# A change to a kernel

A Trainium2 kernel in raw Bass for eight cores. Each change is traced through the code before it is run; then its result is given, and at the end why.

## The inputs

From the reference program:

~~~python
D_MODEL = 1024
BATCH = 8
SEQ = 2048
DEPTH = 1
CHUNK = 64
SSD_HEADS = 16
SSD_HEAD_DIM = 64
SSD_INNER = SSD_HEADS * SSD_HEAD_DIM
SSD_GROUPS = 2
SSD_STATE = 128
SSD_CONV = 4
SSD_SCAN_CHUNK = CHUNK
CONV_DIM = SSD_INNER + 2 * SSD_GROUPS * SSD_STATE
SB_HEADS = 16
SB_HEAD_DIM = 64
SB_INNER = SB_HEADS * SB_HEAD_DIM
SB_BLOCK = 128
N_BRANCH = 2
IN_SIZES = (SSD_INNER, CONV_DIM, SSD_HEADS, SB_INNER, SB_INNER, SB_INNER, SB_INNER, N_BRANCH * D_MODEL)
IN_COLS = sum(IN_SIZES)
EPS = 1e-6
def setup_inputs(seed: int = 0) -> dict:
    key = jax.random.key(seed)
    ks = jax.random.split(key, 16)
    f32 = jnp.float32
    x = jax.random.normal(ks[0], (BATCH, SEQ, D_MODEL), f32)
    norm_pre = 1.0 + 0.05 * jax.random.normal(ks[1], (DEPTH, D_MODEL), f32)
    w_in = jax.random.normal(ks[2], (DEPTH, D_MODEL, IN_COLS), f32) * D_MODEL ** -0.5
    b_gate = 0.02 * jax.random.normal(ks[3], (DEPTH, N_BRANCH * D_MODEL), f32)
    conv_w = jax.random.normal(ks[4], (DEPTH, SSD_CONV, CONV_DIM), f32) * SSD_CONV ** -0.5
    conv_b = 0.02 * jax.random.normal(ks[5], (DEPTH, CONV_DIM), f32)
    u = jax.random.uniform(ks[6], (DEPTH, SSD_HEADS), f32)
    dt0 = jnp.exp(u * (math.log(0.1) - math.log(0.001)) + math.log(0.001))
    dt_bias = dt0 + jnp.log(-jnp.expm1(-dt0))
    a_log = jnp.log(jax.random.uniform(ks[7], (DEPTH, SSD_HEADS), f32, 1.0, 16.0))
    d_skip = 1.0 + 0.05 * jax.random.normal(ks[8], (DEPTH, SSD_HEADS), f32)
    ssd_norm = 1.0 + 0.05 * jax.random.normal(ks[9], (DEPTH, SSD_INNER), f32)
    w_ssd_proj = jax.random.normal(ks[10], (DEPTH, SSD_INNER, D_MODEL), f32) * SSD_INNER ** -0.5
    w_sb_proj = jax.random.normal(ks[11], (DEPTH, SB_INNER, D_MODEL), f32) * SB_INNER ** -0.5
    w_out = jax.random.normal(ks[12], (DEPTH, D_MODEL, D_MODEL), f32) * D_MODEL ** -0.5
    norm_post = 1.0 + 0.05 * jax.random.normal(ks[13], (DEPTH, D_MODEL), f32)
    return {"x": x, "norm_pre": norm_pre, "w_in": w_in, "b_gate": b_gate,
            "conv_w": conv_w, "conv_b": conv_b, "dt_bias": dt_bias, "a_log": a_log,
            "d_skip": d_skip, "ssd_norm": ssd_norm, "w_ssd_proj": w_ssd_proj,
            "w_sb_proj": w_sb_proj, "w_out": w_out, "norm_post": norm_post}
~~~

## The kernel

This version passes the check below. Parts that the changes do not touch are left out, as marked.

~~~python
import numpy as np
import concourse.bass as bass
import concourse.mybir as mybir
from concourse.bass_utils import run_bass_kernel_spmd
F32 = mybir.dt.float32
BF16 = mybir.dt.bfloat16
AF = mybir.ActivationFunctionType
ALU = mybir.AluOpType
L = 2048
D = 1024
NT = 16
EPS = 1e-6
C_ZSSD, C_XBC, C_DT, C_Q, C_K, C_V, C_ZSB, C_G = 0, 1024, 2560, 2576, 3600, 4624, 5648, 6672
NCONST = 6
(CI_ID, CI_LE, CI_GT, CI_ONES, CI_NEGGE, CI_MASKM) = range(6)
NXB = 8
NSLOT = 20
NWT = 6
NSZ = 20
GS = [slice(0, 512), slice(512, 1024)]
def make_consts():
    a = np.arange(128)
    ident = (a[:, None] == a[None, :]).astype(np.float32)
    le = (a[:, None] <= a[None, :]).astype(np.float32)
    gt = (a[:, None] > a[None, :]).astype(np.float32)
    ones = np.ones((128, 128), np.float32)
    negge = -(a[:, None] >= a[None, :]).astype(np.float32)
    maskm = np.where(a[:, None] >= a[None, :], 0.0, 3.0e38).astype(np.float32)
    return np.concatenate([ident, le, gt, ones, negge, maskm], axis=1)
def make_fold():
    k, c, j = np.arange(128)[:, None, None], np.arange(16)[None, :, None], np.arange(32)[None, None, :]
    f = (j < c) | ((j == c) & (k == 127))
    return f.astype(np.float32).reshape(128, 512)
class Sig:
    def __init__(self, nc, name, table):
        self.h = nc.alloc_semaphore(name)
        self.known = table.get(name, {})
        self.made = {}
        self.n = 0
    def up(self, key, by=1):
        self.n += by
        self.made[key] = self.n
        return self.h, by
    def at(self, key):
        return self.h, (self.known[key] if self.known else 1)
class Emptied:
    def __init__(self, a, v):
        self.a, self.v = a, v
    def at(self, key):
        return self.a.at(key) if key in self.a.known else self.v.at(key)
class Lane:
    def __init__(self, e):
        self.e = e
        self.passed = {}
    def wait_ge(self, h, v):
        if self.passed.get(id(h), 0) < v:
            self.passed[id(h)] = v
            self.e.wait_ge(h, v)
class Unit:
    def __init__(self, kind, m, x, g, kd):
        self.kind, self.m, self.x, self.g, self.kd = kind, m, x, g, kd
        self.n = 16 if kind == "v" else 8
        self.cost = 256 if kind == "v" else 512
        self.bank = None
        self.closes = False
        self.key = ("u", kind, x, g, kd)
class Step:
    def __init__(self):
        self.ph, self.first, self.grp = 0, False, []
        self.drain, self.micro_a, self.micro_f = [], [], []
        self.bg_a, self.bg_c, self.bg_f = [], [], []
        self.need_qk, self.need_post = {}, {}
        self.mask_a, self.mask_b, self.mask_e = [], [], []
        self.posts, self.folds = [], []
        self.zload = []
def plan_items():
    items = []
    for qt in range(4):
        items += [("qk", 2 * qt), ("v", qt), ("qk", 2 * qt + 1)]
    return items
def plan_attention():
    P = Step()
    items = plan_items()
    units = []
    for m, (kind, x) in enumerate(items):
        if kind == "v":
            us = [Unit("v", m, x, t, 0) for t in range(NT - 2, -1, -2)]
        else:
            us = [Unit("qk", m, x, g, kd) for g in (3, 2, 1, 0) for kd in range(2)]
        us[-1].closes = True
        units += us
    order = []
    for qt in range(4):
        order += [2 * qt] * 16 + [2 * qt + 1] * 8
    zunits = [Unit("z", u, j, g, 0) for u, (j, g) in enumerate([(j, g) for g in (2, 3) for j in range(4)])]
    done = {}
    free = [5, 6, 7]
    pos = dict(u=0, c=0, z=0, zc=0, credit=0, z0=False, z1=False)
    bank = {}
    def one(seq, u, c):
        if c == 0:
            u.bank = free.pop(0)
        if seq and seq[-1][0] is u:
            seq[-1] = (u, seq[-1][1], c + 1)
        else:
            seq.append((u, c, c + 1))
        if c + 1 == u.n:
            free.append(u.bank)
    def bg_one(seq):
        u = units[pos["u"]]
        one(seq, u, pos["c"])
        pos["c"] += 1
        if pos["c"] == u.n:
            done[(u.kind, u.x, u.g, u.kd)] = 1
            pos["u"] += 1
            pos["c"] = 0
        return u.cost
    def bg_step(seq, cur, budget):
        pos["credit"] += budget
        while pos["credit"] > 0:
            k = pos["u"]
            if k == len(units) and cur == 7 and pos["z0"]:
                if pos["z"] == len(zunits):
                    pos["credit"] = 0
                    return
                u = zunits[pos["z"]]
                one(seq, u, pos["zc"])
                pos["zc"] += 1
                if pos["zc"] == u.n:
                    pos["z"] += 1
                    pos["zc"] = 0
                pos["credit"] -= u.cost
                continue
            if not (pos["c"] or (k < len(units) and order[k] < cur + 2)):
                pos["credit"] = 0
                return
            pos["credit"] -= bg_one(seq)
    def need(seq, key):
        while key not in done:
            bg_one(seq)
    P.pre, P.pre2 = [], []
    need(P.pre, ("qk", 0, 0, 1))
    need(P.pre, ("v", 0, 8, 0))
    need(P.pre2, ("v", 0, 4, 0))
    def ssd_lists(c):
        pre = [[("sub", c, 0)], [("sub", c, 1)], [("lim", c, 0)], [("lim", c, 1)]]
        sp = [[("scores", c, 0)], [("mscf", c, 0)], [("yoff", c, 0)], [("yoffm", c, 0)], [("yoff", c, 1), ("xwf", c, 0)],
              [("yoffm", c, 1)], [("yinit", c, 0)], [("state", c, 0)], [("statea", c, 0)], [("state", c, 1), ("yinit", c, 1)],
              [("statea", c, 1)], [("yadd", c, 0)], [("yadd", c, 1), ("nextload", c, 0)]]
        if c == 0:
            sp = [[], [], [], [], [], [], [], [("scores", 0, 0)], [("mscf", 0, 0)], [("xwf", 0, 0)], [("yinit", 0, 0)],
                  [("state", 0, 0)], [("statea", 0, 0)], [("state", 0, 1), ("yinit", 0, 1)], [("statea", 0, 1)],
                  [("nextload", 0, 0)]] + pre
        else:
            sp = [[("ev", c - 1, 0)]] + sp + pre
        ex = [[], [("expo", c, 0)], [("expo", c, 1), ("attn", c, 0)], [("attn", c, 1), ("diag", c, 0)],
              [("diaga", c, 0), ("diag", c, 1)], [("diaga", c, 1), ("gate", c, 0), ("nextseg", c, 0)],
              [("sq", c, 0), ("gate", c, 1), ("prevb", c, 0)], [("sq", c, 1), ("prevb", c, 1)],
              [("norm", c, 0), ("norm", c, 1)], [("tr", c, 0)]]
        return sp, ex
    takes = {"scores": "sc", "yoff": "yo", "state": "st", "diag": "dg", "tr": "tr"}
    gives = {"mscf": "sc", "yoffm": "yo", "statea": "st", "diaga": "dg", "ev": "tr"}
    def idle(n, c):
        return (n in ("yoff", "yoffm", "yadd") and c == 0) or (n in ("xwf", "state", "statea", "prevb", "nextload", "nextseg") and c == NT - 1)
    def run_micro(seq, m):
        used = False
        for n, c, g in m:
            if idle(n, c):
                continue
            if n in takes:
                bank[(takes[n], c, g)] = free.pop(0)
                used = True
            if n in gives:
                free.append(bank[(gives[n], c, g)])
            seq.append((n, c, g))
        return used
    tasks, groups = [], []
    for hp in range(8):
        for Qs in ((3, 0), (2, 1)):
            blocks = []
            base = 0
            for u, Q in enumerate(Qs):
                nblk = 4 * Q + 4
                for idx in range(nblk):
                    c = nblk - 1 - idx
                    i = c - 4 * Q
                    blocks.append(dict(hp=hp, Q=Q, u=u, idx=idx, c=c, i=i, q0=max(i, 0) * 128, slot=base + c, n_blocks=nblk,
                                       part=int(nblk > 8 and c < 8), closes=c == 0 or (nblk > 8 and c == 8)))
                base += nblk
            for ph in range(2):
                tl = [dict(T, ph=ph) for T in blocks]
                tasks += tl
                st_ = 2 if ph else 1
                for k_ in range(0, len(tl), st_):
                    groups.append(tl[k_:k_ + st_])
    slot_prev, wt_prev = {}, {}
    for n, T in enumerate(tasks):
        T["n"] = n
    for n, T in enumerate(tasks):
        if T["ph"] == 0:
            T["over"] = slot_prev.get(T["slot"])
        else:
            T["src"] = next(X for X in tasks[n - 1::-1] if X["ph"] == 0 and X["slot"] == T["slot"])
            slot_prev[T["slot"]] = T
            T["wt_over"] = wt_prev.get(n % NWT)
            wt_prev[n % NWT] = T
    P.tasks = tasks
    late, queue, unfolded = [], [], []
    lists = [ssd_lists(c) for c in range(NT)]
    def masks(seq):
        for T in late:
            T["age"] += 1
        while late and late[0]["age"] >= 2 - late[0]["ph"]:
            seq.append(late.pop(0))
    def folds(seq, n, atleast):
        ready = [T for T in unfolded if T["n"] <= n - (3 if T["i"] >= 0 else 2)]
        if len(ready) < atleast and not any(T["closes"] for T in ready):
            return
        for T in ready:
            unfolded.remove(T)
            seq.append(T)
    def room(T, folding, m):
        w = 512 - T["q0"]
        cols = 3 * w - 60
        if folding:
            cols -= 240 + sum(min(280, 532 - X["q0"]) for X in folding)
        for n, c, g in m:
            cols -= {"scores": 280, "yoff": 530, "state": 530, "diag": 600, "tr": 1100}.get(n, 0) if not idle(n, c) else 0
        return cols
    P.steps = []
    ex = []
    for gi in range(len(groups) + 2):
        S = Step()
        P.steps.append(S)
        grp = groups[gi] if gi < len(groups) else []
        prv = groups[gi - 1] if 0 < gi <= len(groups) else []
        ph = grp[0]["ph"] if grp else 0
        first = bool(grp) and (not prv or prv[0]["ph"] != ph)
        S.ph, S.first, S.grp = ph, first, grp
        if first:
            if ph == 0:
                sp, ex = lists.pop(0)
                queue += sp
            else:
                while queue:
                    run_micro(S.drain, queue.pop(0))
                if not lists:
                    ex = ex[1:] + [[("ev", NT - 1, 0)]]
                queue += ex
        if ph == 0:
            for T in grp:
                S.need_qk[T["n"]] = []
                need(S.need_qk[T["n"]], ("qk", T["hp"], T["Q"], 1))
                need(S.need_qk[T["n"]], ("qk", T["hp"], T["c"] // 4, 1))
                folds(S.folds, T["n"], 4)
                unfolded.append(T)
        while first and ph == 1 and late:
            S.mask_a.append(late.pop(0))
        if ph == 1:
            used = run_micro(S.micro_a, queue.pop(0)) if queue else False
            if prv[0]["idx"] == 0 and not prv[0]["u"]:
                bg_step(S.bg_a, grp[0]["hp"], 5 * 512)
            elif first:
                pass
            elif not used:
                bg_step(S.bg_a, grp[0]["hp"], 1024 if grp[1]["q0"] >= 256 or grp[0]["q0"] >= 256 else 512)
        for T in (groups[gi - 2] if gi >= 2 else []):
            if T["ph"] == 1:
                S.posts.append(T)
                S.need_post[T["n"]] = []
                need(S.need_post[T["n"]], ("v", T["hp"] // 2, T["c"] - T["c"] % 2, 0))
        if ph == 1:
            masks(S.mask_b)
            if first:
                S.folds += unfolded
                unfolded.clear()
            for k, T in enumerate(grp):
                S.need_qk[T["n"]] = []
                need(S.need_qk[T["n"]], ("qk", T["hp"], T["Q"], 1))
                need(S.need_qk[T["n"]], ("qk", T["hp"], T["c"] // 4, 1))
                if k == 0 and first:
                    bg_step(S.bg_c, T["hp"], 512)
        if not pos["z0"] and pos["u"] >= len(units) - 16 and not (pos["u"] == len(units) - 16 and pos["c"]):
            pos["z0"] = True
            S.zload.append(0)
        if not pos["z1"] and pos["u"] == len(units):
            pos["z1"] = True
            S.zload.append(1)
        if ph == 0:
            masks(S.mask_e)
        for T in grp:
            T["age"] = 0
            late.append(T)
        if grp and ph == 0:
            m = queue.pop(0) if queue else []
            bg_step(S.bg_f, grp[0]["hp"], room(grp[0], S.folds, m) + (512 if first else 0))
            run_micro(S.micro_f, m)
    P.tail_micro, P.tail_bg = [], []
    while queue:
        run_micro(P.tail_micro, queue.pop(0))
    while pos["z"] < len(zunits):
        u = zunits[pos["z"]]
        one(P.tail_bg, u, pos["zc"])
        pos["zc"] += 1
        if pos["zc"] == u.n:
            pos["z"] += 1
            pos["zc"] = 0
    P.bank, P.units, P.zunits, P.items = bank, units, zunits, items
    P.ends = {}
    for T in tasks:
        P.ends[(T["hp"], T["ph"])] = T["n"]
    P.after_item = {}
    for u in units:
        if u.closes:
            P.after_item[u.m] = u.key
    return P
def plan_front():
    F = Step()
    zt = list(range(NT))
    F.z_at = {}
    for t in range(-1, NT):
        F.z_at[t] = [zt.pop(0) for _ in range(2 if 3 <= t < 5 else 1 if t >= 5 else 0)]
    F.z_rest = zt
    first9 = [(b, g) for b in range(3) for g in range(3)]
    F.proj_at = {}
    for t in range(-1, NT):
        F.proj_at[t] = [first9.pop(0) for _ in range(2 if t >= 13 else 0)]
    F.proj_rest = first9
    zq = [(t, 1) for t in range(NT)]
    F.zq = {}
    for i in range(12):
        F.zq[(i, "a")] = [zq.pop(0) for _ in range(3 if i >= 10 else 0)]
        F.zq[(i, "b")] = [zq.pop(0) for _ in range(1 if 3 <= i + 2 < 12 else 0)]
        F.zq[(i, "c")] = [zq.pop(0) for _ in range(1 if i == 0 else 0)]
    turn = []
    for t in range(-1, NT):
        turn += [(x, 0) for x in F.z_at[t]]
    turn += [(x, 0) for x in F.z_rest]
    for i in range(12):
        for w in "abc":
            turn += F.zq[(i, w)]
    F.z_turn = {z: n for n, z in enumerate(turn)}
    return F
def plan_merge():
    M = Step()
    zunits = [(j, g) for g in (2, 3) for j in range(4)]
    M.zrest = [(0, j, g) for g in (0, 1) for j in range(4)] + [(1, j, g) for g in range(4) for j in range(4)]
    free = list(range(NSZ))
    gq = [[], [], [], []]
    M.place, M.over, M.gates_at, M.raw_at, M.gates_d0 = {}, {}, {}, {}, {}
    user = {}
    def silu(hp, g):
        k = free.pop(0)
        M.place[(hp, g)] = k
        M.over[(hp, g)] = user.get(k)
        gq[g].append((k, hp))
    def gate(g, seq):
        k, hp = gq[g].pop(0)
        user[k] = (hp, g)
        free.append(k)
        seq.append((hp, g))
    nraw = 0
    for n, (i2, j, g) in enumerate(M.zrest):
        silu(4 * i2 + j, g)
        M.gates_at[n] = []
        for g_ in (0, 1):
            while len(gq[g_]) > 2:
                gate(g_, M.gates_at[n])
        M.raw_at[n] = None
        if n >= 8 and nraw < 8:
            j, g = zunits[nraw]
            silu(j, g)
            M.raw_at[n] = (nraw, j, g)
            nraw += 1
    for g in range(4):
        M.gates_d0[g] = []
        while gq[g]:
            gate(g, M.gates_d0[g])
    return M
def program(nc, table):
    def din(name, shape):
        return nc.dram_tensor(name, list(shape), F32, kind="ExternalInput").ap()
    x_d = din("x", [L, D])
    w_in = din("w_in", [D, 8720])
    wssd_d = din("w_ssd_proj", [D, D])
    wsb_d = din("w_sb_proj", [D, D])
    wout_d = din("w_out", [D, D])
    cst_d = din("cst", [128, NCONST * 128])
    npre_d = din("npre_pc", [128, 8])
    npost_d = din("npost_bc", [128, D])
    ssdn_d = din("ssdn_bc", [128, D])
    bgate_d = din("bgate_pc", [128, 16])
    convw_d = din("convw_pc", [128, 48])
    convb_d = din("convb_pc", [128, 12])
    hv_d = din("headvec_bc", [128, 48])
    fold_d = din("fold", [128, 512])
    y_d = nc.dram_tensor("y", [L, D], F32, kind="ExternalOutput").ap()
    cs_dr = nc.dram_tensor("cs_rows", [256, 128], F32).ap()
    sz_dr = nc.dram_tensor("sz_rows", [L, 1024], BF16).ap()
    xs_dr = nc.dram_tensor("xs_rows", [L, 1024], BF16).ap()
    bt_dr = nc.dram_tensor("bt_rows", [L, 256], BF16).ap()
    bc_dr = nc.dram_tensor("bc_feat", [4, 128, L], BF16).ap()
    yn_dr = nc.dram_tensor("yn_feat", [NT, 128, 1024], BF16).ap()
    og_dr = nc.dram_tensor("og_feat", [8, 128, L], BF16).ap()
    w_in_v = w_in.rearrange("(c p) e -> p c e", p=128)
    wssd_v = wssd_d.rearrange("(c p) e -> p c e", p=128)
    wsb_v = wsb_d.rearrange("(c p) e -> p c e", p=128)
    wout_v = wout_d.rearrange("(c p) e -> p c e", p=128)
    F, P, M = plan_front(), plan_attention(), plan_merge()
    bank_of = P.bank
    def sb(name, shape, dt=F32):
        return nc.alloc_sbuf_tensor(name, list(shape), dt)
    cf = sb("cf", [128, NCONST * 128], F32)
    cb = sb("cb", [128, NCONST * 128], BF16)
    def CF(i):
        return cf[:, i * 128:(i + 1) * 128]
    def CB(i):
        return cb[:, i * 128:(i + 1) * 128]
    npre = sb("npre", [128, 8])
    bgate = sb("bgate", [128, 16])
    convw = sb("convw", [128, 48])
    convb = sb("convb", [128, 12])
    hv = sb("hv", [128, 48])
    hT = sb("hT", [128, 8, L], BF16)
    psall = nc.alloc_psum_tensor("ps", [128, 8, 512], F32)
    ps = [psall[:, i, :] for i in range(8)]
    def psbf(i):
        return ps[i].bitcast(BF16)
    wst = [sb("wst%d" % i, [128, 8, 512], BF16) for i in range(2)]
    mhalf = sb("mhalf", [128, 2])
    m0 = (nc.sbuf_base, nc.sbuf_top)
    qT, kT, vtok = [], [], []
    for i in range(2):
        qT.append(sb("qT%d" % i, [128, L], BF16))
        kT.append(sb("kT%d" % i, [128, L], BF16))
        vtok.append(sb("vtok%d" % i, [128, NT, 256], BF16))
    dkeep = sb("dkeep", [128, 2, NT, 16])
    exa = sb("exa", [128, 3, NT, 16])
    fold = sb("fold_c", [128, 16, 32], BF16)
    zraw = [qT[0][:, 1024 * a:1024 * a + 1024].bitcast(F32) for a in range(2)]
    zraw += [kT[0][:, 1024 * a:1024 * a + 1024].bitcast(F32) for a in range(2)]
    zraw += [vtok[0][:, 4 * a:4 * a + 4, :].bitcast(F32).rearrange("p a b -> p (a b)") for a in range(4)]
    mC = (nc.sbuf_base, nc.sbuf_top)
    region = sb("region", [128, 4 * D])
    dts = region[:, 0:1792].rearrange("p (k t h) -> p k t h", k=7, t=NT)
    csT = region[:, 2560:2816].rearrange("p (k l) -> p k l", k=2)
    aneg = region[:, 2816:2832]
    xmore = sb("xmore", [128, (NXB - 4) * D])
    xbuf = [region[:, i * D:(i + 1) * D] for i in range(4)] + [xmore[:, i * D:(i + 1) * D] for i in range(NXB - 4)]
    hb = [sb("hb%d" % i, [128, D], BF16) for i in range(2)]
    junk = sb("junk", [128, D], BF16)
    stat = sb("stat", [128, 2 * NT])
    wz = sb("wz", [128, 8, 1040], BF16)
    xraw = [sb("xraw%d" % i, [128, 3 + L]) for i in range(3)]
    acc = [sb("acc%d" % i, [128, L]) for i in range(2)]
    xcT = [sb("xcT%d" % i, [128, L], BF16) for i in range(2)]
    zst = [sb("zst%d" % i, [128, 512], BF16) for i in range(4)]
    xst = [sb("xst%d" % i, [128, 8, 128], BF16) for i in range(4)]
    nc.sbuf_base, nc.sbuf_top = mC
    ssdn = sb("ssdn", [128, D])
    spt = sb("spt", [128, NSLOT, 2, 512], BF16)
    carry = [sb("carry%d" % i, [128, 256], BF16) for i in range(3)]
    wtb = [sb("wtb%d" % i, [128, 2, 512], BF16) for i in range(NWT)]
    ogst = [sb("ogst%d" % i, [128, 512], BF16) for i in range(2)]
    sz = [sb("sz%d" % i, [128, 1024], BF16) for i in range(2)]
    xsc = [sb("xsc%d" % i, [128, 1024], BF16) for i in range(2)]
    bct = [sb("bct%d" % i, [128, 4, 128], BF16) for i in range(2)]
    btk = [sb("btk%d" % i, [128, 256], BF16) for i in range(2)]
    seg = sb("seg", [128, 16, 128])
    xw = sb("xw", [128, 1024], BF16)
    msc = sb("msc", [128, 256])
    attnT = sb("attnT", [128, 16, 128], BF16)
    yA = sb("yA", [128, 1024])
    yB = sb("yB", [128, 1024])
    gn = sb("gn", [128, 1024], BF16)
    ynst = sb("ynst", [128, 1024], BF16)
    prev = sb("prev", [128, 1024])
    prevbf = sb("prevbf", [128, 1024], BF16)
    sst = sb("sst", [128, 8])
    nc.sbuf_base, nc.sbuf_top = m0
    mergedT = sb("mergedT", [128, 8, L], BF16)
    wA = sb("wA", [128, 8, 1024], BF16)
    wB = sb("wB", [128, 8, 1024], BF16)
    ynT = sb("ynT", [128, NT, 1024], BF16)
    ogG = sb("ogG", [128, 4, 8, 512], BF16)
    szt = [sb("szt%d" % i, [128, 512], BF16)[:] for i in range(4)]
    szt += [mergedT[:, 4 + i // 4, (i % 4) * 512:(i % 4) * 512 + 512] for i in range(16)]
    npost = sb("npost", [128, D])
    fin = sb("fin", [128, D])
    st2 = sb("st2", [128, 4 * NT])
    gs = [sb("gs%d" % i, [128, 512]) for i in range(2)]
    tt = [sb("tt%d" % i, [128, 512]) for i in range(2)]
    gjunk = wB[:, 0:2, 512:1024]
    xr = []
    for t in range(NT):
        g_, j_ = t // 4, t % 4
        if j_ < 2:
            xr.append(ynT[:, 4 * g_ + 2 * j_:4 * g_ + 2 * j_ + 2, :].bitcast(F32).rearrange("p a b -> p (a b)"))
        else:
            xr.append(ogG[:, g_, 4 * (j_ - 2):4 * (j_ - 2) + 4, :].bitcast(F32).rearrange("p a b -> p (a b)"))
    sigs = []
    def sig(name):
        sigs.append((name, Sig(nc, name, table)))
        return sigs[-1][1]
    filled = [sig("filled%d" % i) for i in range(8)]
# ... lines 506 to 539 left out
    def z_place(t, hf):
        n = F.z_turn[(t, hf)]
        return 6 + n % 2, n % 4
    def item_w(m):
        i_, h_ = 1 - (m % 4) // 2, m % 2
        return i_, h_, wst[i_][:, :, h_ * 256:(h_ + 1) * 256]
    def proj_bank(cbk, g):
        return 2 + (cbk * 4 + g) % 4
    def heads(ap):
        return ap.rearrange("p (h d) -> p h d", h=8)
    def carry_of(T):
        return 2 * T["part"] if T["n_blocks"] > 8 else 1
    def sp_ap(T):
        return spt[:, T["slot"], :, T["q0"]:512]
    def tensor(e):
        pe = Lane(e)
        held = {}
        def take(b, key):
            if b in held:
                pe.wait_ge(*emptied[b].at(held[b]))
            held[b] = key
        def proj_g(cbk, g):
            b, key = proj_bank(cbk, g), ("xp", cbk, g)
            take(b, key)
            pe.wait_ge(*d_wst[(cbk // 4) % 2][0].at(("xw", cbk // 4)))
            for t in range(4 * g, 4 * g + 4):
                pe.wait_ge(*emptied[t % 2].at(("hT", t)))
            wt, coff = wst[(cbk // 4) % 2], (cbk % 4) * 128
            for c in range(8):
                ins = e.matmul(ps[b][:], lhsT=wt[:, c, coff:coff + 128], rhs=hT[:, c, g * 512:(g + 1) * 512],
                               start=(c == 0), stop=(c == 7))
            ins.then_inc(*filled[b].up(key))
# ... lines 572 to 584 left out
        def trans(cbk):
            if not 0 <= cbk < 10:
                return
            src = xcT[cbk % 2]
            pe.wait_ge(*silued.at(cbk))
            for half_ in range(2):
                take(half_, ("t", cbk))
                for i in range(8):
                    t = half_ * 8 + i
                    ins = e.transpose(out=psbf(half_)[:, i * 128:(i + 1) * 128], in_=src[:, t * 128:(t + 1) * 128],
                                      identity=CB(CI_ID))
                ins.then_inc(*filled[half_].up(("t", cbk)))
# ... lines 597 to 643 left out
        for i in range(12):
# ... lines 645 to 666 left out
            if i == 4:
                pe.wait_ge(*d_cf.at(0))
                pe.wait_ge(*dt_dve.at("a"))
                for k_, ci in enumerate((CI_LE, CI_GT, CI_ONES)):
                    b, off = 6 + k_ // 2, (k_ % 2) * 256
                    if off == 0:
# ... lines 673 to 726 left out
        def slot_wait(T):
            n = T["n"]
            if n >= 2:
                pe.wait_ge(*weighed.at(n - 2))
        def qk(T, opens):
            hp, q0, c, Q = T["hp"], T["q0"], T["c"], T["Q"]
            par, b0 = hp % 2, 2 * (T["n"] % 2)
            bg(S.need_qk[T["n"]])
# ... lines 735 to 738 left out
            for a_ in range(2):
                pr = slice(64 * a_, 64 * a_ + 64)
                ins = e.matmul(ps[b0 + a_][:, q0:512], lhsT=kT[par][pr, c * 128:(c + 1) * 128],
                               rhs=qT[par][pr, Q * 512 + q0:(Q + 1) * 512], start=opens,
                               stop=T["ph"] == 0 or not opens, skip_group_check=True)
            if T["ph"] == 0 or not opens:
                ins.then_inc(*logits.up(T["n"]))
        def cum(T, opens):
            q0 = T["q0"]
            b0 = 2 * (T["n"] % 2)
            sap = sp_ap(T)
            X = T["src"]
# ... lines 751 to 756 left out
            for a_ in range(2):
                ins = e.matmul(ps[b0 + a_][:, q0:512], lhsT=CB(CI_NEGGE), rhs=sap[:, a_, :], start=opens, stop=not opens,
                               skip_group_check=True)
            if not opens:
                ins.then_inc(*logits.up(T["n"]))
        def fold_sums(T):
            hp, Q, c, q0 = T["hp"], T["Q"], T["c"], T["q0"]
            if T["idx"] == 0:
                take(4, ("fold", hp, Q))
# ... lines 766 to 771 left out
            for half_ in range(2):
                lo, hi = max(q0, 256 * half_), 256 * half_ + 256
                if lo >= hi:
                    continue
# ... lines 776 to 783 left out
        for S in P.steps:
            ssd(S.drain)
            if S.ph == 0:
                for T in S.grp:
                    qk(T, True)
                for T in S.folds:
                    fold_sums(T)
            ssd(S.micro_a)
            bg(S.bg_a)
            for T in S.posts:
                hp, q0, c, Q, idx = T["hp"], T["q0"], T["c"], T["Q"], T["idx"]
                qt, j = hp // 2, hp % 2
                bg(S.need_post[T["n"]])
                u = unit_at[("v", qt, c - c % 2, 0)]
                pe.wait_ge(*emptied[u.bank].at(u.key))
# ... lines 799 to 801 left out
                if T["i"] >= 0:
                    pe.wait_ge(*masked.at(T["n"]))
                w_ = wtb[T["n"] % NWT]
                for a_ in range(2):
                    ins = e.matmul(ps[4][64 * a_:64 * a_ + 64, q0:512],
                                   lhsT=vtok[qt % 2][:, c, j * 128 + 64 * a_:j * 128 + 64 * a_ + 64], rhs=w_[:, a_, q0:512],
                                   start=(idx == 0), stop=(c == 0), skip_group_check=True)
                if c == 0:
# ... lines 810 to 812 left out
            if S.ph == 1:
                A_, B_ = S.grp
# ... lines 815 to 817 left out
                qk(B_, True)
                for T in S.folds:
                    fold_sums(T)
                cum(B_, False)
            bg(S.bg_f)
            ssd(S.micro_f)
        ssd(P.tail_micro)
# ... lines 825 to 838 left out
        for n in range(4):
            zsb_mm(n)
        for n in range(len(M.zrest) - 4):
            zsb_mm(n + 4)
        for d in range(8):
# ... lines 844 to 882 left out
    def d_gate(d):
        return (d + 1) % 2
    def scalar(e):
        act = Lane(e)
        def square(t):
            act.wait_ge(*d_x[t % NXB].at(t))
            if t:
                act.wait_ge(*squared.at(t - 1))
            e.activation(out=junk[:], in_=xbuf[t % NXB], func=AF.Square, scale=1.0 / 32.0,
                         accum_out=stat[:, 2 * t:2 * t + 1]).then_inc(*squared.up(t))
        def z_out(t, hf):
            b, k_ = z_place(t, hf)
            act.wait_ge(*filled[b].at(("z", t, hf)))
            if F.z_turn[(t, hf)] >= 4:
                act.wait_ge(*d_zst[k_].at(F.z_turn[(t, hf)] - 4))
            e.activation(out=zst[k_][:], in_=ps[b][:], func=AF.Silu).then_inc(*emptied[b].a.up(("z", t, hf)))
        def evac(cbk, g):
            b = proj_bank(cbk, g)
            act.wait_ge(*filled[b].at(("xp", cbk, g)))
            if cbk >= 3:
                act.wait_ge(*tapped.at((cbk - 3, 0)))
            e.activation(out=xraw[cbk % 3][:, 3 + g * 512:3 + (g + 1) * 512], in_=ps[b][:], func=AF.Copy).then_inc(
                *emptied[b].a.up(("xp", cbk, g)))
        def ident(cbk):
            for g in range(4):
                act.wait_ge(*emptied[proj_bank(cbk, g)].at(("xp", cbk, g)))
            act.wait_ge(*padded.at(cbk % 3))
            act.wait_ge(*d_convw.at(0))
            act.wait_ge(*d_convb.at(0))
            if cbk >= 2:
                act.wait_ge(*silued.at(cbk - 2))
            e.activation(out=acc[cbk % 2][:], in_=xraw[cbk % 3][:, 3:3 + L], func=AF.Identity,
                         scale=convw[:, cbk * 4 + 3:cbk * 4 + 4], bias=convb[:, cbk:cbk + 1]).then_inc(*tap0.up(cbk))
        def silu(cbk):
            act.wait_ge(*tapped.at((cbk, 0)))
            if 2 <= cbk < 12 and cbk - 2 < 10:
                act.wait_ge(*filled[1].at(("t", cbk - 2)))
            if cbk >= 10:
                act.wait_ge(*d_bc[cbk % 2].at(cbk - 2))
            e.activation(out=xcT[cbk % 2][:], in_=acc[cbk % 2][:], func=AF.Silu).then_inc(*silued.up(cbk))
# ... lines 923 to 982 left out
        def ssd(seq):
            for name, c, g in seq:
                if name == "expo":
                    sg = seg[:, g * 8:(g + 1) * 8, :]
                    act.wait_ge(*seg_dve.at(("lim", c, g)))
                    e.activation(out=sg, in_=sg, func=AF.Exp).then_inc(*seg_act.up((c, g)))
        for S in P.steps:
            ssd(S.drain)
            ssd(S.micro_a)
            for T in S.grp:
                n, q0 = T["n"], T["q0"]
                b0 = 2 * (n % 2)
                act.wait_ge(*logits.at(n))
                if T["ph"] == 0:
                    dst, fn, over = sp_ap(T), AF.Softplus, T["over"]
                    if over is not None:
                        act.wait_ge(*logits.at(over["n"]))
                else:
                    dst, fn, over = wtb[n % NWT][:, :, q0:512], AF.Exp, T["wt_over"]
                    if over is not None:
                        if over["c"] == 0:
                            act.wait_ge(*filled[4].at(("pv", over["hp"], over["Q"])))
                        else:
                            act.wait_ge(*valued.at(over["n"]))
                e.activation(out=dst, in_=psall[:, b0:b0 + 2, q0:512], func=fn).then_inc(*weighed.up(n))
            ssd(S.micro_f)
        ssd(P.tail_micro)
        attention_over(act)
        for n in range(len(M.zrest)):
            i2, j, g = M.zrest[n]
            k, over = M.place[(4 * i2 + j, g)], M.over[(4 * i2 + j, g)]
# ... lines 1014 to 1042 left out
    def front_over(l):
        l.wait_ge(*filled[z_place(15, 1)[0]].at(("z", 15, 1)))
        l.wait_ge(*silued.at(11))
        l.wait_ge(*tapped.at((11, 0)))
        for k_ in range(4):
            l.wait_ge(*d_zst[k_].at(28 + k_))
            l.wait_ge(*d_xst[k_].at((9 if k_ >= 2 else 8, k_ % 2)))
        for k_ in range(2):
            l.wait_ge(*d_bc[k_].at(10 + k_))
        l.wait_ge(*d_cs.at(0))
# ... lines 1053 to 1065 left out
    def vector(e):
        dve = Lane(e)
        def evac(cbk, g):
            b = proj_bank(cbk, g)
            dve.wait_ge(*filled[b].at(("xp", cbk, g)))
            e.tensor_copy(out=xraw[cbk % 3][:, 3 + g * 512:3 + (g + 1) * 512], in_=ps[b][:]).then_inc(
                *emptied[b].v.up(("xp", cbk, g)))
# ... lines 1073 to 1282 left out
        def mask(seq):
            for T in seq:
                if T["i"] < 0:
                    continue
                n = T["n"]
                dst = sp_ap(T) if T["ph"] == 0 else wtb[n % NWT][:, :, T["q0"]:512]
                dve.wait_ge(*weighed.at(n))
                e.tensor_tensor(out=dst[:, :, 0:128], in0=dst[:, :, 0:128],
                                in1=CB(CI_MASKM).unsqueeze(1).to_broadcast([128, 2, 128]), op=ALU.min).then_inc(*masked.up(n))
        def folded(seq):
            for T in seq:
                if T["closes"]:
                    hp, Q, k = T["hp"], T["Q"], carry_of(T)
                    dve.wait_ge(*filled[4].at(("fold", hp, Q, T["c"])))
                    if (hp, Q) not in ((0, 3), (0, 0)):
                        dve.wait_ge(*d_carry[k].at(carry_before(hp, Q) + (3,)))
                    ins = e.tensor_copy(out=carry[k][:], in_=ps[4][:, 0:256])
                    if T["c"]:
                        ins.then_inc(*part_out.up((hp, Q)))
                    else:
                        ins.then_inc(*emptied[4].v.up(("fold", hp, Q)))
        for S in P.steps:
            ssd(S.drain)
            if S.ph == 0:
                for T in S.grp:
                    bg(S.need_qk[T["n"]])
                folded(S.folds)
            mask(S.mask_a)
            ssd(S.micro_a)
            bg(S.bg_a)
            if S.ph == 1:
                bg(S.need_qk[S.grp[0]["n"]])
                bg(S.bg_c)
                bg(S.need_qk[S.grp[1]["n"]])
                folded(S.folds)
            for T in S.posts:
                bg(S.need_post[T["n"]])
                if T["c"] == 0:
                    hp, Q = T["hp"], T["Q"]
# ... lines 1322 to 1327 left out
            mask(S.mask_e)
            bg(S.bg_f)
            ssd(S.micro_f)
        ssd(P.tail_micro)
        bg(P.tail_bg)
        attention_over(dve)
        zn = {(4 * i2 + j, g): n for n, (i2, j, g) in enumerate(M.zrest)}
        def gates(seq):
            for hp, g in seq:
                dve.wait_ge(*d_ogl[g].at(0))
                if (hp, g) in zn:
                    n = zn[(hp, g)]
                    dve.wait_ge(*emptied[n % 4].at(("zs", n)))
                else:
                    dve.wait_ge(*raw_silu.at((hp, g)))
                e.tensor_tensor(out=ogG[:, g, hp, :], in0=ogG[:, g, hp, :], in1=szt[M.place[(hp, g)]], op=ALU.mult).then_inc(
                    *og_gated.up((hp, g)))
        for n in range(len(M.zrest)):
            gates(M.gates_at[n])
        for d in range(8):
# ... lines 1348 to 1377 left out
    def carry_before(hp, Q):
        return {3: (hp - 1, 2), 0: (hp - 1, 1), 2: (hp, 3), 1: (hp, 0)}[Q]
    def og_before(hp, Q):
        return {3: (hp - 1, 1), 0: (hp - 1, 2), 2: (hp, 0), 1: (hp, 3)}[Q]
    def gpsimd(e):
        pool = Lane(e)
        def rstd(t):
            ss, rs = stat[:, 2 * t:2 * t + 1], stat[:, 2 * t + 1:2 * t + 2]
            pool.wait_ge(*squared.at(t))
            e.tensor_scalar(out=ss, in0=ss, scalar1=EPS, scalar2=None, op0=ALU.add).then_inc(*rstd_ready.up((t, 0)))
            pool.wait_ge(*rstd_ready.at((t, 0)))
            pool.wait_ge(*half.at(0))
            e.tensor_tensor(out=rs, in0=ss, in1=mhalf[:, 0:1], op=ALU.pow).then_inc(*rstd_ready.up((t, 1)))
        def item_load(m):
            if m >= len(P.items):
                return
            i_, h_, wt = item_w(m)
# ... lines 1395 to 1438 left out
        def loads(seq):
            for u, c0, c1 in seq:
                if c1 == u.n and u.closes:
                    item_load(u.m + 4)
        def ssd(seq):
            for name, c, g in seq:
                if name == "sq":
                    pool.wait_ge(*y_sq.at((c, g)))
                    if c > 0:
                        pool.wait_ge(*normed.at((c - 1, g)))
                    e.tensor_scalar(out=sst[:, 2 + g:3 + g], in0=sst[:, g:g + 1], scalar1=1.0 / 512, scalar2=EPS,
                                    op0=ALU.mult, op1=ALU.add).then_inc(*y_rs.up((c, g, 0)))
                    pool.wait_ge(*y_rs.at((c, g, 0)))
                    e.tensor_tensor(out=sst[:, 4 + g:5 + g], in0=sst[:, 2 + g:3 + g], in1=mhalf[:, 0:1], op=ALU.pow).then_inc(
                        *y_rs.up((c, g, 1)))
# ... lines 1454 to 1456 left out
        for S in P.steps:
            ssd(S.drain)
            if S.ph == 0:
                for T in S.grp:
                    loads(S.need_qk[T["n"]])
            ssd(S.micro_a)
            loads(S.bg_a)
            if S.ph == 1:
                loads(S.need_qk[S.grp[0]["n"]])
                loads(S.bg_c)
                loads(S.need_qk[S.grp[1]["n"]])
            for T in S.posts:
                loads(S.need_post[T["n"]])
            for k in S.zload:
                u = unit_of[P.after_item[9 + 2 * k]]
                pool.wait_ge(*filled[u.bank].at(u.key))
                e.dma_start(out=wst[1 - k][:], in_=w_in_v[:, :, C_ZSB + 512 * k:C_ZSB + 512 * k + 512]).then_inc(
                    *d_wst[1 - k][0].up("zsb%d" % k, 16))
            loads(S.bg_f)
            ssd(S.micro_f)
        ssd(P.tail_micro)
        attention_over(pool)
        def load_ab(d):
            if d < 8:
                cs_ = slice(d * 128, (d + 1) * 128)
                e.dma_start(out=wA[:, :, cs_], in_=wssd_v[:, :, cs_]).then_inc(*d_wA[d].up(0, 16))
                e.dma_start(out=wB[:, :, cs_], in_=wsb_v[:, :, cs_]).then_inc(*d_wB[d].up(0, 16))
        def load_gate(d):
            i = d_gate(d)
            if d == 0:
                pool.wait_ge(*filled[3].at(("zs", 7)))
            elif d == 1:
                pool.wait_ge(*filled[3].at(("zs", 23)))
            else:
                pool.wait_ge(*filled[4 * (((d - 2) * 4 + 3) % 2) + 3].at(("m", d - 2, 3)))
            for k_ in range(2):
                e.dma_start(out=wst[i][:, :, k_ * 128:k_ * 128 + 128],
                            in_=w_in_v[:, :, C_G + k_ * 1024 + d * 128:C_G + k_ * 1024 + d * 128 + 128]).then_inc(
                    *d_wst[i][k_].up(("gate", d), 16))
# ... lines 1496 to 1512 left out
    def sync(e):
        sp = Lane(e)
        def load_x(t):
            if t >= NXB:
                sp.wait_ge(*h_ready[t % 2].at(t - NXB))
                sp.wait_ge(*squared.at(t - NXB))
            e.dma_start(out=xbuf[t % NXB], in_=x_d[t * 128:(t + 1) * 128, :]).then_inc(*d_x[t % NXB].up(t, 16))
        def z_store(t, hf):
            b, k_ = z_place(t, hf)
            sp.wait_ge(*emptied[b].at(("z", t, hf)))
            e.dma_start(out=sz_dr[t * 128:(t + 1) * 128, hf * 512:(hf + 1) * 512], in_=zst[k_][:]).then_inc(
                *d_zst[k_].up(F.z_turn[(t, hf)], 16))
# ... lines 1525 to 1567 left out
        def load_seg(c):
            for g in range(2):
                if c > 0:
                    sp.wait_ge(*attn_ready.at((c - 1, g)))
                e.dma_start(out=seg[:, g * 8:(g + 1) * 8, :].rearrange("p h l -> p (h l)"),
                            in_=cs_dr[c * 16 + g * 8:c * 16 + g * 8 + 8, :].rearrange("h l -> (h l)").unsqueeze(0).to_broadcast(
                                [128, 1024])).then_inc(*d_seg[g].up(c, 16))
        def load_chunk(c):
            k_ = c % 2
            rows = slice(c * 128, (c + 1) * 128)
            if c >= 2:
                b = bank_of[("dg", c - 2, 1)]
                sp.wait_ge(*filled[b].at(("dg", c - 2, 1)))
                sp.wait_ge(*gated.at((c - 2, 1)))
            e.dma_start(out=xsc[k_][:], in_=xs_dr[rows, :]).then_inc(*d_chunk[k_][0].up(c, 16))
            e.dma_start(out=bct[k_][:], in_=bc_dr.rearrange("k p l -> p k l")[:, :, rows]).then_inc(*d_chunk[k_][1].up(c, 16))
            e.dma_start(out=btk[k_][:], in_=bt_dr[rows, :]).then_inc(*d_chunk[k_][2].up(c, 16))
            e.dma_start(out=sz[k_][:], in_=sz_dr[rows, :]).then_inc(*d_chunk[k_][3].up(c, 16))
        def ssd(seq):
            for name, c, g in seq:
                if name == "nextload":
                    load_chunk(c + 1)
                elif name == "nextseg":
                    load_seg(c + 1)
                elif name == "ev":
                    b = bank_of[("tr", c, 0)]
                    sp.wait_ge(*emptied[b].at(("tr", c, 0)))
                    e.dma_start(out=yn_dr[c], in_=ynst[:]).then_inc(*d_yn.up(c, 16))
# ... lines 1596 to 1598 left out
        for S in P.steps:
            ssd(S.drain)
            ssd(S.micro_a)
            for T in S.folds:
                if T["closes"]:
                    hp, Q, c, k = T["hp"], T["Q"], T["c"], carry_of(T)
# ... lines 1605 to 1609 left out
                    for x in range(4):
                        a_, q_ = x // 2, 256 * (x % 2)
                        e.dma_start(out=spt[127:128, T["slot"]:T["slot"] + end - c, a_, q_:q_ + 256],
                                    in_=carry[k][32 * x + c:32 * x + end, :]).then_inc(*d_carry[k].up((hp, Q, x), 16))
            for T in S.posts:
                if T["c"] == 0:
                    hp, Q = T["hp"], T["Q"]
# ... lines 1617 to 1646 left out
        def _(e):
            tensor(e)
        @block.scalar
        def _(e):
            scalar(e)
        @block.vector
        def _(e):
            vector(e)
        @block.gpsimd
        def _(e):
            gpsimd(e)
        @block.sync
        def _(e):
            sync(e)
    return {name: s.made for name, s in sigs}
def build():
    table = program(bass.Bass("TRN2", target_bir_lowering=False), {})
    nc = bass.Bass("TRN2", target_bir_lowering=False)
    program(nc, table)
    return nc
def prep_inputs(inputs):
# ... lines 1668 to 1687 left out
    for b in range(8):
        m = dict(shared)
        m["x"] = np.ascontiguousarray(x[b])
        in_maps.append(m)
    return in_maps
def kernel(**inputs):
    in_maps = prep_inputs(inputs)
    nc = build()
    res = run_bass_kernel_spmd(nc, in_maps, core_ids=list(range(8)))
    return np.stack([np.asarray(r["y"], dtype=np.float32) for r in res.results], axis=0)
~~~

## The check

Each version is built for the chip and then run in the instruction-level simulator with its race detector on. The run must end, and the outputs must be finite and agree with the reference within bounds. A version can fail by a data race, a semaphore race, a deadlock, NaN or inf, wrong values, a read of memory that it has not written, or a refusal by the build. The simulator fills memory that was never written with NaN and refuses most reads of bytes that still belong to an earlier tile.

## Change 1, to the kernel above

~~~diff
--- before.py
+++ after.py
@@ -1,3 +1,4 @@
+import itertools
 import numpy as np
 import concourse.bass as bass
 import concourse.mybir as mybir
@@ -15,7 +16,7 @@
 (CI_ID, CI_LE, CI_GT, CI_ONES, CI_NEGGE, CI_MASKM) = range(6)
 NXB = 8
 NSLOT = 20
-NWT = 6
+NWT = 8
 NSZ = 20
 GS = [slice(0, 512), slice(512, 1024)]
 def make_consts():
@@ -213,23 +214,27 @@
         while late and late[0]["age"] >= 2 - late[0]["ph"]:
             seq.append(late.pop(0))
     def folds(seq, n, atleast):
-        ready = [T for T in unfolded if T["n"] <= n - (3 if T["i"] >= 0 else 2)]
+        ready = list(itertools.takewhile(lambda T: T["n"] <= n - (5 if T["i"] >= 0 else 2), unfolded))
         if len(ready) < atleast and not any(T["closes"] for T in ready):
             return
         for T in ready:
             unfolded.remove(T)
             seq.append(T)
-    def room(T, folding, m):
+    def room(T, folding, posts, m):
         w = 512 - T["q0"]
         cols = 3 * w - 60
+        if posts:
+            cols -= 240 + sum(532 - X["q0"] for X in posts)
         if folding:
             cols -= 240 + sum(min(280, 532 - X["q0"]) for X in folding)
         for n, c, g in m:
             cols -= {"scores": 280, "yoff": 530, "state": 530, "diag": 600, "tr": 1100}.get(n, 0) if not idle(n, c) else 0
         return cols
+    exps = [k for k, g in enumerate(groups) if g[0]["ph"] == 1]
+    post_at = {k + 3 for k in exps[0::2]}
     P.steps = []
     ex = []
-    for gi in range(len(groups) + 2):
+    for gi in range(len(groups) + 3):
         S = Step()
         P.steps.append(S)
         grp = groups[gi] if gi < len(groups) else []
@@ -264,11 +269,10 @@
                 pass
             elif not used:
                 bg_step(S.bg_a, grp[0]["hp"], 1024 if grp[1]["q0"] >= 256 or grp[0]["q0"] >= 256 else 512)
-        for T in (groups[gi - 2] if gi >= 2 else []):
-            if T["ph"] == 1:
-                S.posts.append(T)
-                S.need_post[T["n"]] = []
-                need(S.need_post[T["n"]], ("v", T["hp"] // 2, T["c"] - T["c"] % 2, 0))
+        for T in (groups[gi - 3] + groups[gi - 2] if gi in post_at else []):
+            S.posts.append(T)
+            S.need_post[T["n"]] = []
+            need(S.need_post[T["n"]], ("v", T["hp"] // 2, T["c"] - T["c"] % 2, 0))
         if ph == 1:
             masks(S.mask_b)
             if first:
@@ -293,7 +297,7 @@
             late.append(T)
         if grp and ph == 0:
             m = queue.pop(0) if queue else []
-            bg_step(S.bg_f, grp[0]["hp"], room(grp[0], S.folds, m) + (512 if first else 0))
+            bg_step(S.bg_f, grp[0]["hp"], room(grp[0], S.folds, S.posts, m) + (512 if first else 0))
             run_micro(S.micro_f, m)
     P.tail_micro, P.tail_bg = [], []
     while queue:
~~~

### Trace

1. The hunks, in order.
- `import itertools` is added.
- `NWT` goes from 6 to 8: two more `wtb` tiles of [128, 2, 512] BF16, and `n % NWT` picks another tile.
- `folds` delays diagonal blocks from `n - 3` to `n - 5`, and takes a prefix of `unfolded` instead of a filter. This touches PSUM bank 4 and `carry`.
- `room` gains `posts`, which lowers the background budget.
- `post_at` is new, and the loop runs `len(groups) + 3` steps.
- Posts come from groups `gi - 3` and `gi - 2` together, only at steps in `post_at`. This touches bank 4, `wtb`, `valued` and the plan of background units.
- The call of `room` passes `S.posts`.

2. Space, per partition.
- Up to `mhalf`: 3072 + 1536 + 32 + 64 + 192 + 48 + 192 + 32768 + 16384 + 8 = 54296.
- Then `qT`, `kT`, `vtok` 32768, `dkeep` 2048, `exa` 3072, `fold` 1024: 93208 at `mC`.
- Attention buffers: `ssdn` 4096, `spt` 40960, `carry` 1536, `wtb` 8 x 2048 = 16384, `ogst` 2048, `sz` 4096, `xsc` 4096, `bct` 2048, `btk` 1024, `seg` 8192, `xw` 2048, `msc` 1024, `attnT` 4096, `yA` and `yB` 8192, `gn` and `ynst` 4096, `prev` 4096, `prevbf` 2048, `sst` 32, together 110112.
- The sum is 203320. The Trainium skill (SBUF) gives about 208 KiB usable, 212992. It fits with about 9,500 bytes over, as far as printed allocations show.

3. Does every exponent group get posted exactly once? Each (hp, Qs) has 20 blocks: 20 single groups in phase 0, 10 pairs in phase 1. With offsets inside the phase-1 run, `exps[0::2]` holds 0, 2, 4, 6, 8. Posts fall at offset 3 for groups 0 and 1, at 5 for 2 and 3, at 9 for 6 and 7. Offset 11 takes 8 and 9, and is the second step of the next phase 0. Every run has ten groups, so the pairing never slips. With G groups the last `k` is G - 2, its posts are at G + 1, and the loop ends at G + 2. The dropped `ph == 1` test is implied. In the extra steps `grp` is empty and `prv` is guarded by `gi <= len(groups)`.

4. Do eight `wtb` tiles suffice, or does ScalarE wait for a post that TensorE has yet to reach? Task n overwrites the tile of n - 8 inside a run, so group j needs the posts of group j - 4. Take even k: group k + 4 needs group k and group k + 5 needs k + 1, both posted at step k + 3, where TensorE issues posts before that step's logits. Group k + 3 needs k - 1, posted at k + 1. TensorE at step k + 3 needs exponents of k and k + 1 only, then `weighed.at(n - 2)`. No cycle appears.
Across runs: n = 60 has slot 4 and `wt_prev` gives 36; n = 64 gives 32. Those are tail groups of the earlier run, posted at offset 11, well before. `over["c"] == 0` selects `filled[4]`, otherwise `valued`. The increments themselves are among the left-out lines 810 to 812; posts keep ascending n, so their counts keep their order.

5. Are the masks written before the posts that read them? A phase-1 group enters `late` with age 0 and is taken one step later. Group k + 1 is masked at step k + 2, and the post is at k + 3 behind `pe.wait_ge(*masked.at(T["n"]))`. For group 9 the mask is in `mask_e` of the first phase-0 step, one step before offset 11. DVE therefore queues the mask before any wait belonging to that post. For blocks without a mask, the `weighed` wait would be in lines 799 to 801, left out and unaltered.

6. Bank 4 serves folds and posts; can their accumulation groups interleave? Posts run from phase-1 offset 3 to phase-0 offset 1. First fold of a run, by hand with r relative to its start: blocks 0 to 3 are diagonal. At r = 7 the prefix is 0, 1, 2 (3 is not <= 2), fewer than four and none closing. At r = 8 it is 0 to 6. So folding starts at r = 8, six steps or more after the last post.
The pair (8, 9) does not share a Q with (6, 7) in the (3, 0) run; in the (2, 1) run Q changes after group 5. Either way a pair never straddles a Q, and new groups start on `idx == 0`. The wait for emptying before the post is in the left-out lines; for folds, `take(4, ("fold", hp, Q))` is printed.

7. Does the fold order survive? (3, 0): 0 to 6 at r = 8, the closing block 7 at r = 9, 8 to 11 at 13, 12 to 15 at 17, and 16 to 19 remain for the first phase-1 step via `S.folds += unfolded`.
(2, 1): block 3 is diagonal and closes part 0. At r = 8 blocks 0 to 6 are taken, so blocks 4 to 6 of part 1 follow the close in one batch. The earlier threshold did this too, taking 0 to 4 at r = 6. Whether block 4 waits for `part_out` lies in left-out lines 766 to 771; the new batch only appends blocks behind block 4. Next come 7 to 10 at r = 12 and 11 at 13. At r = 19 only 12, 13, 14 are ready, so eight blocks go to the first phase-1 step. DVE runs `mask(S.mask_a)` before `folded` there, so masks are ready. `takewhile` is what keeps block 16 from going ahead of 12, whose `idx == 0` opens the bank.

8. Are the late carries in time? Q = 1 closes at block 19, which the earlier rule also left for that first step, since 19 <= 17 fails at r = 19. `cum` of Q = 1 begins at group 6. The wait inside `cum` is left out. The DVE copy still waits for `d_carry[k].at(carry_before(hp, Q) + (3,))`, and TensorE's stop between fold batches has DVE's `folded` in the same step or an earlier one.

9. Background work: `room` may now be strongly negative at offset 1, where four posts cost about 240 + 4 x (532 - q0). Credit below zero merely skips the `while`. `need` still forces every q, k and v unit before use, in the order that the engines walk `need_qk`, `bg_*` and `need_post`. One open unit, plus at most one transient SSD bank or `tr`, fits the three banks 5 to 7. All units finish in hp 7 by need, so both `zload` entries occur, and leftover z units go to `tail_bg`.

10. Is a shared `vtok` half overwritten under a later post? Posts of hp 1 end at offset 1 of hp 2; units of v for qt 2 are allowed only from `cur` = 3 by `order[k] < cur + 2`, or earlier only by need, which names hp 4. That leaves a wide distance in the plan; the actual evacuation wait is left out. `attention_over` is left out as well, and the last post still raises the same `("pv", hp, Q)` key.

11. Forecast: no printed line gives a fault. The riskiest new access is the reuse of `wtb[n % 8]` while posts lag three steps; it is closed by `act.wait_ge(*valued.at(over["n"]))` with the `filled[4]` case, and no deadlock follows because groups k and k + 1 are posted at step k + 3, before group k + 4. A pass is expected; the residual risk is in the left-out waits around bank 4.

Verdict before the run: it passes the check (chance of passing: 88 in 100).

### Result

The version passed the check. It also gave the right result on a Trainium2 chip.

## Why change 1 passed

A near version deadlocked:

~~~text
DeadlockException: Deadlock detected!
simulate(): machine quiescent with 5 timeline(s) still parked — deadlock:
  Core 0: DVE waits for PE, PE waits for DVE.
  Core 0: DVE is stuck at I-12331 (EventSemaphore, just before kernel.py:1302): filled4 (Sem104) is 17 and must be >= 18. PE I-1917 (Matmult, kernel.py:781) would add 1, but comes 16 instructions after I-1901, where PE is stuck; 94 more instructions would add to it.
  Core 0: PE is stuck at I-1901 (EventSemaphore, just before kernel.py:781): part_out (Sem181) is 1 and must be >= 2. DVE I-12333 (TensorCopy, kernel.py:1302) would add 1, but comes 2 instructions after I-12331, where DVE is stuck; 14 more instructions would add to it.
[cut]
~~~

From that version to this one:

~~~diff
--- before.py
+++ after.py
@@ -1,2 +1,3 @@
+import itertools
 import numpy as np
 import concourse.bass as bass
@@ -214,5 +215,5 @@
             seq.append(late.pop(0))
     def folds(seq, n, atleast):
-        ready = [T for T in unfolded if T["n"] <= n - (5 if T["i"] >= 0 else 2)]
+        ready = list(itertools.takewhile(lambda T: T["n"] <= n - (5 if T["i"] >= 0 else 2), unfolded))
         if len(ready) < atleast and not any(T["closes"] for T in ready):
             return
~~~

The place most easily broken is the fold order in the (2, 1) run. For Q = 2 there are 12 blocks: 0 to 3 are diagonal, block 3 (`c == 8`) closes part 0, and block 4 opens part 1. The new rule holds a diagonal block until `n - 5` but others only until `n - 2`, so block 4 becomes ready at r = 6 and block 3 at r = 8.

The near version's filter gives 0, 1, 2, 4, 5 at r = 7: five blocks, enough for `atleast`, with block 3 left behind. TensorE then meets block 4's fold before block 3's. Its wait on `part_out` needs the DVE copy after block 3, and that copy waits for `filled[4]` from a TensorE fold queued later. The message shows this cycle: `part_out` is 1 and must reach 2, and DVE waits for `filled4`. `folded` raises `part_out` only where a closing block has `c` other than 0, so the first count belongs to (0, 3) and the second to (0, 2).

`itertools.takewhile` stops at the first block that is not ready, so at r = 7 only 0, 1, 2 qualify and at r = 8 blocks 0 to 6 go together, block 3 ahead of 4. In the (3, 0) run the skipped block 3 shares part 0 with 4 and 5, which is why that run got through. The rule comes from the code and the message.

The trace in hindsight. The forecast was right. Step 7 decided it: its batch 0 to 6 at r = 8 puts the closing block 3 before block 4, recounted correctly. Its last sentence is false: "`takewhile` is what keeps block 16 from going ahead of 12". Block 12 is ready at r = 17 and 16 only at r = 18, so a filter also keeps 12 first. What `takewhile` prevents is 4 passing 3 at r = 7, and 16 passing 15 at r = 19, where the filter gives 12, 13, 14, 16, 17. Step 4 has a harmless slip: task 36 is in group 8 and is posted at offset 11, but task 32 is in group 6, whose posts fall at offset 9. The `part_out` wait lay in left-out lines; the message confirms that TensorE has it. Steps 4, 6, 8 and 10 also rested partly on left-out waits; the pass settles these for this check.

To carry over. When a change gives members of one ordered list different ready delays, run the selection by hand at the step where a slower member precedes faster ones, and check whether a skipped member closes a part that the next one waits for.
